# A change to a kernel

A Trainium2 kernel in raw Bass. Each change is traced through the code before it is run; then its result is given, and at the end why.

## The inputs

From the reference program:

~~~python
D_MODEL = 1024
BATCH = 1
SEQ = 1024
DEPTH = 1
DEC_BATCH = 8
DEC_SEQ = 1
PAST_LEN = 512
PAGE_SIZE = 128
N_META = 16
N_HEADS = 16
N_KV_HEADS = 4
HEAD_DIM = 64
ATTN_WIDTH = N_HEADS * HEAD_DIM
IDX_HEADS = 4
IDX_DIM = 64
TOP_K_MAX = 256
Q_BLOCK = 128
D_INNER = 2 * D_MODEL
SSD_HEAD_DIM = 64
SSD_HEADS = D_INNER // SSD_HEAD_DIM
SSD_GROUPS = 4
HEADS_PER_GROUP = SSD_HEADS // SSD_GROUPS
D_STATE = 128
CONV_W = 4
CONV_DIM = D_INNER + 2 * SSD_GROUPS * D_STATE
CHUNK = 128
D_FF = ((8 * D_MODEL // 3 + 127) // 128) * 128
EPS = 1e-6
IN_SPLITS = (ATTN_WIDTH, N_KV_HEADS * HEAD_DIM, N_KV_HEADS * HEAD_DIM, IDX_HEADS * IDX_DIM, IDX_DIM, IDX_HEADS,
             D_INNER, CONV_DIM, SSD_HEADS, D_MODEL, D_MODEL)
IN_COLS = sum(IN_SPLITS)
kernel_name = "hybrid_dsa_ssd_macaron_step"
~~~

The reference program's inputs, by name, type and shape:

~~~text
x_prompt: float32 [1, 1024, 1024]
x_sample: float32 [8, 1, 1024]
cache_k: float32 [1, 40, 128, 4, 64]
cache_v: float32 [1, 40, 128, 4, 64]
cache_kidx: float32 [1, 40, 128, 64]
state_ssm: float32 [1, 8, 32, 64, 128]
state_conv: float32 [1, 8, 3, 3072]
page_table: int32 [8, 4]
meta_tokens: float32 [16, 1024]
g_ffn1: float32 [1, 1024]
w_ffn1_gate: float32 [1, 1024, 2816]
w_ffn1_up: float32 [1, 1024, 2816]
w_ffn1_down: float32 [1, 2816, 1024]
g_mix: float32 [1, 1024]
w_in: float32 [1, 1024, 9060]
g_q: float32 [1, 64]
g_k: float32 [1, 64]
conv_w: float32 [1, 4, 3072]
conv_b: float32 [1, 3072]
dt_bias: float32 [1, 32]
a_log: float32 [1, 32]
d_skip: float32 [1, 32]
g_ssd_norm: float32 [1, 2048]
w_attn_out: float32 [1, 1024, 1024]
w_ssd_out: float32 [1, 2048, 1024]
w_o: float32 [1, 1024, 1024]
g_ffn2: float32 [1, 1024]
w_ffn2_gate: float32 [1, 1024, 2816]
w_ffn2_up: float32 [1, 1024, 2816]
w_ffn2_down: float32 [1, 2816, 1024]
~~~

## The kernel

This version passes the check below. Parts that the changes do not touch are left out, as marked.

~~~python
from contextlib import ExitStack
import concourse.bass as bass
from concourse import mybir
ALU = mybir.AluOpType
ACT = mybir.ActivationFunctionType
F32 = mybir.dt.float32
F32R = mybir.dt.float32r
BF16 = mybir.dt.bfloat16
I32 = mybir.dt.int32
U32 = mybir.dt.uint32
AX_X = mybir.AxisListType.X
P = 128
D = 1024
KD = D // P
META, SEQ, NS = 16, 1024, 8
L = META + SEQ
T = L + NS
NT = (L + P - 1) // P
LAST = L - (NT - 1) * P
CH = [(0, 352), (352, 352), (704, T - 704)]
HD, NH, NKV = 64, 16, 4
TOPK = min(256, L // 4)
# ... lines 23 to 25 left out
DI, DSTATE, SH, SG = 2048, 128, 32, 4
CONVD = DI + 2 * SG * DSTATE
DFF = 2816
NF = DFF // P
# ... lines 30 to 33 left out
FFN_TILES = 3 * NF
N_IN = 16 + 16 + 8 + 8 + 24
TILE_FFN1 = 0
TILE_IN = FFN_TILES
TILE_AO = TILE_IN + N_IN
TILE_SO = TILE_AO + 8
TILE_WO = TILE_SO + 16
TILE_FFN2 = TILE_WO + 8
ORD_FFN1 = 0
ORD_IN = NF
ORD_AO = ORD_IN + N_IN // 2
ORD_SO = ORD_AO + 4
ORD_WO = ORD_SO + 8
ORD_FFN2 = ORD_WO + 4
class Chain:
    def __init__(self, eng, sem):
        self.eng, self.sem, self.n = eng, sem, 0
    def step(self, ins):
        ins.then_inc(self.sem, 1)
        self.n = self.n + 1
        return ins
    def run(self, ins):
        self.step(ins)
        self.settle()
    def settle(self):
        self.eng.wait_ge(self.sem, self.n)
def build(nc, A, O):
    ctx = ExitStack()
    with ctx:
        ctx.enter_context(nc.allow_non_contiguous_dma(reason="small parameter vectors"))
        def sem(name):
            return ctx.enter_context(nc.semaphore(name))
        BASE = 16512
        top = {}
        def at(name, shape, dt=F32, off=0):
            return nc.alloc_sbuf_tensor_at(name, shape, dt, offset=off)
        class Region:
            def __init__(self, off, size):
                self.off, self.end, self.cur = off, off + size, off
            def take(self, name, shape, dt=F32):
                n = 1
                for s in shape[1:]:
                    n *= s
                n = (n * (2 if dt == BF16 else 4) + 31) // 32 * 32
                t = at(name, shape, dt, self.cur)
                self.cur += n
                assert self.cur <= self.end, (name, self.cur - self.end)
                return t
        XB = KD * T * 4
        r = Region(BASE, 229344 - BASE)
        hhi = r.take("hhi", [P, KD, T], F32R)
        hlo = r.take("hlo", [P, KD, T], F32R)
        R1 = r.cur
        X = r.take("X", [P, KD, T])
        wraw = r.take("wraw", [P, 2, 1024])
        WHI = r.cur
        whi = r.take("whi", [P, 2, 1024], F32R)
        wlo = r.take("wlo", [P, 2, 1024], F32R)
        ident = r.take("ident", [P, P])
        ones = r.take("ones", [P, P])
# ... lines 94 to 107 left out
        eps = r.take("eps", [P, 1])
# ... lines 109 to 115 left out
        qis = r.take("qis", [P, 2, NS])
        kxs = r.take("kxs", [P, NS])
        kis = r.take("kis", [NS, 68])
        ksam = r.take("ksam", [NS, 256])
# ... lines 120 to 128 stand in the diff
        wlod = at("wlod", [P, 2, 1024], F32R, AR + 8192)
        XIN = a.cur
        hidhi = a.take("hidhi", [P, 2, T], F32R)
        hidlo = a.take("hidlo", [P, 2, T], F32R)
        sg = a.take("sg", [P, T])
        hidf = a.take("hidf", [P, T])
        xin = Region(XIN, AEND - XIN).take("xin", [P, NT, D])
        qT = at("qT", [P, KD, T], F32, R1)
        a = Region(AR, AEND - AR)
# ... lines 138 to 159 left out
        SOFF = {t: sum(WID[2:t]) for t in range(2, NT)}
# ... lines 161 to 210 left out
        setA = ctx.enter_context(nc.psum_tensor("setA", [P, 3, 512], F32))
        setB = ctx.enter_context(nc.psum_tensor("setB", [P, 3, 512], F32))
        bankC = ctx.enter_context(nc.psum_tensor("bankC", [P, 512], F32))
        bankD = ctx.enter_context(nc.psum_tensor("bankD", [P, 512], F32))
        SETS = [setA, setB]
        CD = [bankC, bankD]
# ... lines 217 to 223 stand in the diff
        raw_loaded = [sem("raw_loaded0"), sem("raw_loaded1")]
        w_hi = sem("w_hi")
        w_split = sem("w_split")
        gemm_done = [sem("gemm_doneA"), sem("gemm_doneB")]
        gemm_evac = [sem("gemm_evacA"), sem("gemm_evacB")]
        sq_done = sem("sq_done")
# ... lines 230 to 235 stand in the diff
        down_evac = sem("down_evac")
        x_spilled = sem("x_spilled")
        outs_done = sem("outs_done")
        N_OUT = [0]
        def store(eng, dst, src):
            N_OUT[0] += 1
            return eng.dma_start(dst, src).then_inc(outs_done, 16)
# ... lines 243 to 248 left out
        def load_tile(sp, n, half, slot, src, first=False):
            if not first:
                sp.wait_ge(w_split, n - 1)
            dst = dst_cols(slot) if len(src.shape) == 3 else wraw[:, slot, :]
            sp.dma_start(dst, src).then_inc(raw_loaded[slot], 16)
        def split_tile(pool, n, half, slot, used=None, hi=None, lo=None):
            hi, lo = (whi, wlo) if hi is None else (hi, lo)
            pool.wait_ge(raw_loaded[slot], half * 16 + 16)
# ... lines 257 to 261 left out
            pool.tensor_tensor(lo[:, slot, :], wraw[:, slot, :], hi[:, slot, :].bitcast(F32),
                               ALU.subtract).then_inc(w_split, 1)
        def products(pe, out, w1, w2, r1, r2, start, stop):
            pe.matmul(out, w1, r1, start=start, stop=False)
            pe.matmul(out, w1, r2, start=False, stop=False)
            return pe.matmul(out, w2, r1, start=False, stop=stop)
        def gemm_tile(pe, n, q, slot, ready=None, free=True, hh=None, hl=None):
            hh, hl = (hhi, hlo) if hh is None else (hh, hl)
            pe.wait_ge(w_split, n + 1)
            for c, (o, w) in enumerate(CH):
                if ready is not None:
                    pe.wait_ge(ready[0], ready[1] + c + 1)
                if free:
                    pe.wait_ge(gemm_evac[slot], 3 * (q - 1) + c + 1)
                for k in range(KD):
                    mm = products(pe, SETS[slot][:, c, 0:w], whi[:, slot, bass.ts(k, P)],
# ... lines 278 to 283 stand in the diff
                ch.run(pool.memset(t[tuple(slice(None) for _ in t.shape)], val))
            ch.run(pool.iota(piota[:, :], pattern=[[0, 1]], base=0, channel_multiplier=1))
            ch.run(pool.affine_select(out=ident[:, :], in_=ident[:, :], compare_op=ALU.not_equal, fill=1.0,
                                       base=0, pattern=[[-1, P]], channel_multiplier=1))
            for h in range(2):
                ch.run(pool.memset(blk[h * HD:(h + 1) * HD, h * HD:(h + 1) * HD], 1.0))
                ch.run(pool.memset(hm[h * HD:(h + 1) * HD, h:h + 1], 1.0))
            ch.run(pool.affine_select(out=tri[:, :], in_=tri[:, :], compare_op=ALU.is_ge, fill=0.0,
# ... lines 292 to 299 left out
        PARAMS = []
        for t, name in ((g1, "g_ffn1"), (gm, "g_mix"), (g2, "g_ffn2")):
            PARAMS.append((t[:, :], A[name][0].rearrange("(k p) -> p k", p=P)))
        for h in range(2):
            hs = slice(h * HD, (h + 1) * HD)
            PARAMS.append((gq[hs, :], A["g_q"][0].rearrange("(p a) -> p a", a=1)))
            PARAMS.append((gk[hs, :], A["g_k"][0].rearrange("(p a) -> p a", a=1)))
            PARAMS.append((dsk[hs, :], A["d_skip"][0].rearrange("(k h) -> h k", h=2)[h].partition_broadcast(HD)))
        for j in range(4):
            PARAMS.append((cw[:, :, j], A["conv_w"][0, j].rearrange("(k p) -> p k", p=P)))
        PARAMS.append((cb[:, :], A["conv_b"][0].rearrange("(k p) -> p k", p=P)))
        PARAMS.append((gssd[:, :], A["g_ssd_norm"][0].rearrange("(k p) -> p k", p=P)))
        PARAMS.append((dtb[:, :], A["dt_bias"][0].rearrange("(p a) -> p a", a=1)))
        PARAMS.append((nega[:, :], A["a_log"][0].rearrange("(p a) -> p a", a=1)))
# ... lines 314 to 352 stand in the diff
                      (A["w_ffn2_gate"], A["w_ffn2_up"], A["w_ffn2_down"])
            return g[0], u[0], d[0]
        def sp_ffn(sp, f):
            g, u, d = ffn_tiles(f)
            n0 = TILE_FFN1 if f == 0 else TILE_FFN2
            for j in range(4):
                load_tile(sp, n0 + j, 0, j % 2, col_tile([g, u][j % 2], (j // 2) * P), first=n0 + j < 2)
# ... lines 360 to 379 left out
            return n // 2 + 16
        def pool_ffn(pool, f):
            n0, q0 = (TILE_FFN1, ORD_FFN1) if f == 0 else (TILE_FFN2, ORD_FFN2)
# ... lines 383 to 389 stand in the diff
                    prev = [(gemm_done[slot], i * 6 + 3 * (q0 + 2)), (gemm_done[0], i * 6 + (3 * (q0 + 1) + 1)),
                            (gemm_done[slot], i * 6 + 3 * (q0 + 3))][j // 2]
                    parts = (whid, wlod) if j // 2 == 1 else (None, None)
                    split_tile(pool, i * 6 + (n0 + 4 + j), i * 3 + raw_count(n0 + 4 + j), slot, prev, *parts)
            n = n0 + FFN_TILES - 2
            for j in range(2):
                split_tile(pool, n + j, raw_count(n + j), j, (gemm_done[0], 6 * (NI - 1) + 3 * (q0 + 1) + 1), whid, wlod)
        def pe_down(pe, f, n, i, last_ready):
            pe.wait_ge(w_split, n + 2)
            pe.wait_ge(hid_ready, last_ready)
            for m in range(KD):
                for c, (o, w) in enumerate(CH):
                    u = 3 * m + c
                    if u >= 2:
                        pe.wait_ge(down_evac, i * 24 + (f * 24 * NI + u - 1))
                    for j in range(2):
# ... lines 406 to 416 stand in the diff
                    gemm_tile(pe, n + j, q, j)
# ... lines 418 to 424 stand in the diff
                if not isinstance(k, int) or k > 0:
                    act.wait_ge(hid_mult, (k - 1) * 3 + (f * 3 * NF + c + 1))
                act.activation(sg[:, o:o + w], setA[:, c, 0:w], ACT.Silu).then_inc(gemm_evac[0], 1)
        def act_ffn(act, f):
            q0 = ORD_FFN1 if f == 0 else ORD_FFN2
            for k in range(2):
                act_gate(act, f, q0 + k, k)
# ... lines 432 to 434 left out
        def dve_hidden(v, f, q, k, j, hch):
            for c, (o, w) in enumerate(CH):
                v.wait_ge(gemm_done[1], q * 3 + c + 1)
                v.wait_ge(gemm_evac[0], q * 3 + c + 1)
                v.tensor_tensor(hidf[:, o:o + w], sg[:, o:o + w], setB[:, c, 0:w], ALU.mult)\
                    .then_inc(hid_mult, 1)
                v.wait_ge(hid_mult, k * 3 + (f * 3 * NF + c + 1))
                v.tensor_copy(hidhi[:, j, o:o + w], hidf[:, o:o + w]).then_inc(gemm_evac[1], 1)
                v.wait_ge(gemm_evac[1], q * 3 + c + 1)
                v.tensor_tensor(hidlo[:, j, o:o + w], hidf[:, o:o + w], hidhi[:, j, o:o + w].bitcast(F32),
                                ALU.subtract).then_inc(hid_ready, 1)
        def dve_down(v, f, i):
            for m in range(KD):
                for c, (o, w) in enumerate(CH):
                    u = 3 * m + c
# ... lines 450 to 456 stand in the diff
            with v.Fori(0, NI - 1) as i:
# ... lines 458 to 465 stand in the diff
        idx_done, idx_relu, idx_acc, sc_masked, mb_ready = (
            sem(n) for n in ("idx_done", "idx_relu", "idx_acc", "sc_masked", "mb_ready"))
        topk_step = sem("topk_step")
# ... lines 469 to 476 left out
        NORM_UNITS = [(t, k, c) for t, k in HEADS[6:] for c in range(3)]
# ... lines 478 to 485 left out
        def sp_in(sp):
            n = TILE_IN
            for j in range(16):
                src = head_src(j)
                if isinstance(src, int):
                    load_tile(sp, n + j, 0, j % 2, col_tile(w_in, src))
                else:
                    sp.wait_ge(w_split, n + j - 1)
# ... lines 494 to 501 left out
        def pool_in(pool, ch):
# ... lines 503 to 520 left out
                                   pattern=[[-1, w]], channel_multiplier=1).then_inc(sc_masked, 1)
            pool_rest(pool, TILE_IN + 18, ORD_IN + 9, (N_IN - 18) // 2)
        def pool_rest(pool, n0, q0, pairs):
            with pool.Fori(0, pairs) as i:
# ... lines 525 to 533 stand in the diff
                o, w = (t * P, QROWS[t]) if t < NT else (L, NS)
                if t >= 2:
                    pe.wait_ge(tok_evac, t - 1)
                pe.transpose(CD[t % 2][0:w, 0:68], kiwi[0:68, o:o + w], ident[0:68, 0:68])
                for k in range(2):
                    mm = pe.transpose(CD[t % 2][0:w, P + k * P:2 * P + k * P], vT[:, k, o:o + w], ident[:, :])
                mm.then_inc(tok_done, 1)
            pe.wait_ge(tok_evac, NT + 1)
            for u, (src, k, c) in enumerate(NORM_UNITS):
# ... lines 543 to 546 left out
                pe.matmul(CD[u % 2][:, 0:w], blk[:, :], nsq[:, u % 2, 0:w], start=True, stop=True).then_inc(nss_done, 1)
            pe.wait_ge(tok_evac, NT + 2)
            for u, (t, h) in enumerate(IDX_UNITS):
# ... lines 550 to 553 left out
                for j in range((WID[t] + 511) // 512):
                    n = min(512, WID[t] - 512 * j)
                    mm = pe.matmul(SETS[u % 2][0:qn, j, 0:n], qiT[hs, h // 2, t * P:t * P + qn],
                                   ki2[hs, 512 * j:512 * j + n], start=True, stop=True)
                mm.then_inc(idx_done, 1)
            pe.wait_ge(idx_relu, len(IDX_UNITS))
            with pe.Fori(0, (N_IN - 16) // 2) as i:
# ... lines 561 to 572 stand in the diff
                        .then_inc(gemm_evac[j % 2], 1)
            act.wait_ge(tok_evac, NT + 1)
            full = (NT - 1) * P
            def token_stores(dst, src, f):
                yield dst[0:full, :].rearrange("(t p) f -> p t f", p=P), src[:, 0:NT - 1, 0:f]
                yield dst[full:L, :], src[0:LAST, NT - 1, 0:f]
# ... lines 579 to 584 left out
            def square(u):
                src, k, c = NORM_UNITS[u]
# ... lines 587 to 589 left out
                act.activation(nsq[:, u % 2, 0:w], src[:, k, o:o + w], ACT.Square).then_inc(nsq_done, 1)
            square(0)
            for u, (src, k, c) in enumerate(NORM_UNITS):
# ... lines 593 to 598 left out
                act.activation(nrt[:, u % 2, 0:w], CD[u % 2][:, 0:w], ACT.Sqrt, bias=eps[:, 0:1],
                               scale=1.0 / HD).then_inc(nrt_done, 1)
# ... lines 601 to 618 left out
            def raw(i, j, first):
                if not first:
                    act.wait_ge(conv_done, i * 2 + (j - 1))
                for c, (o, w) in enumerate(CH):
                    act.wait_ge(gemm_done[j], i * 3 + (3 * q + c + 1))
                    act.activation(xraw[:, j, 4 + o:4 + o + w], SETS[j][:, c, 0:w], ACT.Identity)\
                        .then_inc(gemm_evac[j], 1)
            def out(i, j):
# ... lines 627 to 629 left out
                act.dma_start(xcD[bass.ds(i * 256 + j * P, P), 0:L], cv[:, j, 0:L]).then_inc(conv_out[j], 16)
# ... lines 631 to 639 left out
        def spill_tile_pair(act, dst, func, q, m, i, first):
            for j in range(2):
                if not first:
                    act.wait_ge(spill_out[j], m * 16)
                for c, (o, w) in enumerate(CH):
                    act.wait_ge(gemm_done[j], q * 3 + c + 1)
                    act.activation(spill[:, j, o:o + w], SETS[j][:, c, 0:w], func).then_inc(gemm_evac[j], 1)
# ... lines 647 to 653 stand in the diff
                kd = kit[0:w, t, :] if t < NT else kis[:, :]
                vd = vtok[0:w, t, :] if t < NT else vsam[:, :]
                v.tensor_copy(kd, CD[t % 2][0:w, 0:68])
                v.tensor_copy(vd, CD[t % 2][0:w, P:3 * P]).then_inc(tok_evac, 1)
# ... lines 658 to 678 left out
            for u, (t, h) in enumerate(IDX_UNITS):
                qn, w = QROWS[t], WID[t]
                v.wait_ge(idx_relu, u + 1)
                dst = sc[0:qn, SOFF[t]:SOFF[t] + w]
                if h == 0:
                    v.tensor_scalar(dst, relu[0:qn, u % 2, 0:w], wi9[0:qn, t, 0:1], None, ALU.mult).then_inc(idx_acc, 1)
                else:
                    v.wait_ge(idx_acc, u)
                    v.scalar_tensor_tensor(dst, relu[0:qn, u % 2, 0:w], wi9[0:qn, t, h:h + 1], dst,
                                           ALU.mult, ALU.add).then_inc(idx_acc, 1)
            v.wait_ge(kit_stored, 32)
            rounds = TOPK // 8
            def rounds_of(t, n, first):
                s_ = sc[0:QROWS[t], SOFF[t]:SOFF[t] + WID[t]]
                t8 = top8[0:QROWS[t], :]
                for k in range(n):
                    v.max(t8, s_).then_inc(topk_step, 1)
                    v.wait_ge(topk_step, first * 2 + (2 * k + 1))
                    v.tensor_copy(held[0:QROWS[t], :], t8[:, 0:1])
                    v.match_replace(s_, t8, s_, TAKEN).then_inc(topk_step, 1)
                    v.wait_ge(topk_step, first * 2 + (2 * k + 2))
# ... lines 700 to 719 left out
            def conv(i, j, first):
                b = i * 2 + j
                v.wait_ge(gemm_evac[j], i * 3 + 3 * (q + 1))
# ... lines 723 to 726 left out
                v.tensor_scalar(out, xraw[:, j, 1:1 + L], cw[:, bass.ds(b, 1), 0], cb[:, bass.ds(b, 1)],
                                ALU.mult, ALU.add).then_inc(conv_step, 1)
                v.tensor_copy(rtail[:, bass.ds(b, 1), :], xraw[:, j:j + 1, 4 + T - 24:4 + T])
                for tap in range(1, 4):
                    v.wait_ge(conv_step, n + tap)
                    ins = v.scalar_tensor_tensor(out, xraw[:, j, 1 + tap:1 + tap + L], cw[:, bass.ds(b, 1), tap],
                                                 out, ALU.mult, ALU.add)
                    ins.then_inc(conv_step if tap < 3 else conv_done, 1)
# ... lines 735 to 746 left out
        def phase_over(eng, i):
            eng.drain().then_inc(over[i], 1)
            eng.wait_ge(over[i], 5)
# ... lines 750 to 784 left out
        def pool_attn(pool, ch):
            phase_over(pool, 0)
            pool.wait_ge(pidx_ready, 2)
            for dst, cache, f in ((kg, "cache_k", 256), (vg, "cache_v", 256), (kidxg, "cache_kidx", HD)):
                src = A[cache][0]
                src = src.rearrange("n s h d -> (n s) (h d)") if f == 256 else src.rearrange("n s d -> (n s) d")
# ... lines 791 to 931 left out
        def act_attn(act):
# ... lines 933 to 937 left out
            for t in range(NT + 1):
                w = QROWS[t] if t < NT else NS
                act.wait_ge(kt_done, t + 1)
                dst = kout[0:w, t, :] if t < NT else ksam[:, :]
                act.activation(dst, CD[t % 2][0:w, 0:256], ACT.Identity).then_inc(kt_evac, 1)
            for u, (t, pos) in enumerate(AU):
# ... lines 944 to 948 left out
                act.activation(pr[0:qn, u % 2, 0:w], smx[0:qn, u % 2, 0:w], ACT.Exp, bias=nmax[0:qn, u % 2:u % 2 + 1],
                               scale=-1.0, accum_out=lsum[0:qn, u % 2:u % 2 + 1]).then_inc(exp_done, 1)
# ... lines 951 to 974 left out
        def dve_attn(v, ch):
# ... lines 976 to 1029 left out
            for b in range(NS):
                for c in range(2):
                    r0 = b * NH + c * 8
                    ins = v.tensor_tensor(qzz[:, 2 * b + c, r0:r0 + 8].rearrange("p (g h) -> p g h", h=2),
# ... lines 1034 to 1059 left out
            n0 = 2 * (TOPK // 8) * (NT - 2)
# ... lines 1061 to 1135 left out
        def dve_convtail(v):
# ... lines 1137 to 1144 left out
            for j, x_ in enumerate(taps):
                dst = xcs if j == 0 else ctmp
# ... lines 1147 to 1154 left out
        GW = DI // SG
# ... lines 1156 to 1221 left out
        def sp_ssd(sp):
            def load(c, slot):
                o, w = tok0(c)
                ts = bass.ds(o, w)
# ... lines 1226 to 1230 left out
            def step(c, slot, used, nxt):
                o, w = tok0(c)
                sp.wait_ge(norm_ready, c * NXB + NXB)
                sp.dma_start(sD.rearrange("(b p) t -> p b t", p=P)[:, :, bass.ds(o, w)], y2[:, slot, :, 0:w])\
                    .then_inc(s_stored[slot], 16)
# ... lines 1236 to 1259 left out
        def pe_ssd(pe):
# ... lines 1261 to 1286 left out
            def step(c, slot, used, nxt):
                w = width(c)
                for g in range(SG):
                    s = g % 2
                    n = following(c, g, nxt)
                    if n is not None:
                        front(n[0], n[1], slot_of(c, g, slot), used if g < SG - 1 or slot == 0 else used + 1)
                    two = before(c, g, 2)
                    if two is not None:
                        ssq(*two)
                    wait_u(pe, m_ready, c, g, 0)
                    wait_u(pe, ce_ready, c, g, 0)
                    wait_u(pe, h_added, c, g, SG)
                    wait_u(pe, y2_ready, c, g, 2)
                    for e in range(HG):
                        out = SETS[s][(e % 2) * HD:(e % 2 + 1) * HD, 0, (e // 2) * P:(e // 2) * P + w]
                        pe.matmul(out, xdt[0:w, s, e * HD:(e + 1) * HD], es[0:w, s, e, 0:w], start=True, stop=False)
                        mm = pe.matmul(out, hT[:, (HG * g + e) * HD:(HG * g + e + 1) * HD], ce[:, s, e, 0:w],
                                       start=False, stop=True)
                    mm.then_inc(y_done, 1)
                    wait_u(pe, xw_ready, c, g, 0)
                    wait_u(pe, h_added, c, g, 2)
                    pe.matmul(SETS[s][:, 1, :], btok[0:w, s, :], xw[0:w, s, :], start=True, stop=True).then_inc(st_done, 1)
# ... lines 1310 to 1324 left out
        def act_ssd(act):
# ... lines 1326 to 1352 left out
            def ssq_copy(c, g, slot):
# ... lines 1354 to 1358 left out
                if g == SG - 1:
                    act.wait_ge(ssq_copied, c * 4 + 4)
                    act.activation(ss4[:, slot, :, 0:w], ss4[:, slot, :, 0:w], ACT.Sqrt, bias=eps[:, 0:1],
                                   scale=1.0 / GW).then_inc(root_done, 1)
            def step(c, slot, used, nxt):
                w = width(c)
                for g in range(SG):
                    s = g % 2
                    n = following(c, g, nxt)
                    if n is not None:
                        exps(n[0], n[1], slot_of(c, g, slot), used if g < SG - 1 or slot == 0 else used + 1)
                    two, one = before(c, g, 2), before(c, g, 1)
                    if two is not None:
                        ssq_copy(*two, slot if g >= 2 else 1 - slot)
                    if one is not None:
                        square(*one, slot if g >= 1 else 1 - slot)
# ... lines 1375 to 1381 left out
        def pool_ssd(pool, ch):
# ... lines 1383 to 1399 left out
            def step(c, slot, used, nxt):
                for g in range(SG):
                    n = following(c, g, nxt)
                    if n is not None:
                        scaled(n[0], n[1], slot_of(c, g, slot))
                    hh_ = hT[:, g * GW:(g + 1) * GW].rearrange("p (e q) -> p e q", e=HG)
                    wait_u(pool, y_done, c, g, 0)
                    pool.tensor_tensor(hh_, hh_, cd[:, slot, HG * g:HG * g + HG].unsqueeze(2).to_broadcast([P, HG, HD]),
                                       ALU.mult).then_inc(hc_done, 1)
# ... lines 1409 to 1411 left out
        def dve_ssd(v, ch):
# ... lines 1413 to 1439 left out
            def seg(c, g, slot, used):
# ... lines 1441 to 1448 left out
                for e in range(HG):
                    h = HG * g + e
                    ins = v.tensor_scalar(es[0:w, s, e, 0:w], abc[0:w, slot, h, 0:w], tc[0:w, slot, SH + h:SH + h + 1],
# ... lines 1452 to 1469 left out
            def gate(c, g, slot, used):
# ... lines 1471 to 1474 left out
                for m in range(GB):
                    b = GB * g + m
                    ins = v.scalar_tensor_tensor(y2[:, slot, b, 0:w], xc[:, slot, b, 0:w], dsk[:, b:b + 1],
# ... lines 1478 to 1488 left out
            def norm(c, slot):
# ... lines 1490 to 1492 left out
                v.reciprocal(ss4[:, slot, :, 0:w], ss4[:, slot, :, 0:w]).then_inc(rstd_ready, 1)
# ... lines 1494 to 1497 left out
            def step(c, slot, used, nxt):
                for g in range(SG):
                    n = following(c, g, nxt)
                    ns = slot_of(c, g, slot)
                    if n is not None:
                        seg(n[0], n[1], ns, used if g < SG - 1 or slot == 0 else used + 1)
                    one = before(c, g, 1)
                    if one is not None:
                        gate(*one, slot if g else 1 - slot, used if g or slot == 1 else used - 1)
                        state(*one)
                    if n is not None:
                        weights(n[0], n[1], ns)
                    if g == 2 and not (isinstance(c, int) and c == 0):
                        norm(c - 1, 1 - slot)
# ... lines 1512 to 1541 left out
        xre = at("xre", [P, KD, T], F32, AR)
# ... lines 1543 to 1560 left out
        def sp_tail(sp):
            ao = A["w_attn_out"][0].rearrange("(c h g p) n -> c h p g n", c=2, h=2, g=4)
            def load_ao(m):
                sp.wait_ge(w_split, TILE_AO + m - 1)
# ... lines 1565 to 1609 left out
            sp.dma_start(sraw[:, :, :], sD[0:D, :].rearrange("(k p) t -> p k t", p=P)).then_inc(sraw_loaded, 16)
# ... lines 1611 to 1614 left out
            sp.dma_start(sraw[:, :, :], sD[D:2 * D, :].rearrange("(k p) t -> p k t", p=P)).then_inc(sraw_loaded, 16)
# ... lines 1616 to 1622 left out
            for m in range(KD):
                load_tile(sp, TILE_SO + KD + m, 0, m % 2, col_tile(so[D:2 * D, :], m * P))
                if m == 1:
                    sp.wait_ge(part_ready, 9)
                    sp.dma_start(xre[:, :, :], xD.rearrange("(k p) t -> p k t", p=P)).then_inc(sraw_loaded, 16)
# ... lines 1628 to 1664 left out
        def pe_tail(pe):
# ... lines 1666 to 1670 left out
            for m in range(KD):
                gemm_tile(pe, TILE_AO + m, ORD_AO + m // 2, m % 2, ready=(part_ready, 0) if m == 0 else None)
            pe.wait_ge(smp_dve, 2)
            pe.matmul(bankC[:, 0:NXB * NS], ones[:, :], ysr[:, :, :].rearrange("p k b -> p (k b)"),
                      start=True, stop=True).then_inc(ys_ss, 1)
            for s in (1, 2, 3):
# ... lines 1677 to 1686 stand in the diff
                o, _, w = trow(t)
                if t >= 2:
                    pe.wait_ge(y_evac[0], t - 1)
                    pe.wait_ge(y_evac[1], t - 1)
                for k in range(KD):
                    mm = pe.transpose(SETS[t % 2][0:w, k // 4, k % 4 * P:(k % 4 + 1) * P], X[:, k, o:o + w], ident[:, :])
                mm.then_inc(y_T, 1)
        def act_part(act, s, src, ready):
            for c, (o, w) in enumerate(CH):
                act.wait_ge(ready[0], ready[1] + ready[2] * c)
                if s:
                    act.wait_ge(gemm_done[1], 3 * (PART_ORD[s] - 1) + c + 1)
                act.activation(hhi[:, :, o:o + w], src[:, :, o:o + w], ACT.Identity).then_inc(part_hi, 1)
        def dve_part(v, s, src):
            for c, (o, w) in enumerate(CH):
                v.wait_ge(part_hi, 3 * s + c + 1)
                v.tensor_tensor(hlo[:, :, o:o + w], src[:, :, o:o + w], hhi[:, :, o:o + w].bitcast(F32),
                                ALU.subtract).then_inc(part_ready, 1)
        def act_tail(act):
# ... lines 1706 to 1709 left out
            for i in range(KD):
# ... lines 1711 to 1714 left out
                for k in range(NXB):
                    ins = act.activation(hn[:, s, k, :], h0[:, s, k, :], ACT.Identity, scale=smb[:, 1, k, b:b + 1])
                ins.then_inc(h0_decayed, 1)
                for c, (o, w) in enumerate(CH):
                    act.wait_ge(gemm_done[s], 3 * (ORD_AO + i // 2) + c + 1)
                    act.activation(mixed[:, i, o:o + w], SETS[s][:, c, 0:w], ACT.Identity).then_inc(gemm_evac[s], 1)
            act.wait_ge(ys_ss, 2)
            act.activation(rss[:, :, :], rss[:, :, :], ACT.Sqrt, bias=eps[:, 0:1], scale=1.0 / GW).then_inc(smp_act, 1)
            act_part(act, 1, sraw, (sraw_loaded, 16, 0))
            for i in range(KD):
                for c, (o, w) in enumerate(CH):
                    act.wait_ge(gemm_done[i % 2], 3 * (ORD_SO + i // 2) + c + 1)
                    act.activation(acc[:, i, o:o + w], SETS[i % 2][:, c, 0:w], ACT.Identity)\
# ... lines 1728 to 1735 stand in the diff
        def y_copy(eng, half):
            for t in range(NT):
                _, _, w = trow(t)
                s = t % 2
                eng.wait_ge(y_T, t + 1)
                if t >= 2:
                    eng.wait_ge(y_stored[s], 16 * (t // 2))
                dst, src = yout[0:w, s, half * 512:(half + 1) * 512], SETS[s][0:w, half, :]
                ins = eng.tensor_copy(dst, src) if half == 0 else eng.activation(dst, src, ACT.Identity)
                ins.then_inc(y_evac[half], 1)
        def dve_tail(v, ch):
            dve_part(v, 0, qT)
            for half in range(2):
                v.wait_ge(bct_done, half + 1)
                v.tensor_copy(bct[:, half * 512:(half + 1) * 512], CD[half][0:NS, :]).then_inc(bct_evac, 1)
            v.wait_ge(smp_loaded, 96)
            v.tensor_tensor(smb[:, 0, :, :], smb[:, 0, :, :], xss[:, 0:NXB, :], ALU.mult).then_inc(smp_dve, 1)
            for b in range(NS):
# ... lines 1754 to 1757 left out
                v.tensor_tensor(hn[:, s, :, :], hn[:, s, :, :], bx[:, s, :, :], ALU.add).then_inc(hn_ready, 1)
# ... lines 1759 to 1764 left out
                v.tensor_reduce(ys[:, :, b], h0[:, s, :, :], AX_X, ALU.add).then_inc(ys_done, 1)
# ... lines 1766 to 1772 left out
            v.tensor_reduce(rss[:, :, :], bankC[:, 0:NXB * NS].rearrange("p (g k b) -> p g b k", g=SG, b=NS), AX_X,
                            ALU.add).then_inc(ys_ss, 1)
# ... lines 1775 to 1783 left out
            for m in range(KD):
                s = m % 2
                for c, (o, w) in enumerate(CH):
                    cs = slice(o, o + w)
                    v.wait_ge(gates_loaded[c], 32 * m + 32)
                    v.tensor_tensor(mixed[:, m, cs], mixed[:, m, cs], gates[:, c, 0, 0:w], ALU.mult)
                    v.wait_ge(gemm_done[s], 3 * (PART_ORD[2] + m // 2) + c + 1)
                    v.tensor_tensor(acc[:, m, cs], acc[:, m, cs], SETS[s][:, c, 0:w], ALU.add).then_inc(gemm_evac[s], 1)
                    v.wait_ge(gemm_evac[s], 3 * (PART_ORD[2] + m // 2) + c + 1)
                    ch.run(v.tensor_tensor(acc[:, m, cs], acc[:, m, cs], gates[:, c, 1, 0:w], ALU.mult))
# ... lines 1794 to 1808 stand in the diff
        def _(sp):
            sp.dma_start(xin[0:META, 0, :], A["meta_tokens"]).then_inc(x_loaded[0], 16)
            sp.dma_start(xin[META:P, 0, :], A["x_prompt"][0, 0:P - META, :]).then_inc(x_loaded[0], 16)
# ... lines 1812 to 1829 left out
            pool_ssd(pool, ch)
            pool_tail(pool, ch)
        @block.tensor
# ... lines 1833 to 1838 stand in the diff
                    u = 2 * t + half
                    if u >= 2:
                        pe.wait_ge(xT_evac, u - 1)
                    for k in range(4):
# ... lines 1843 to 1849 stand in the diff
            pe_attn(pe)
            pe_ssd(pe)
            pe_tail(pe)
        @block.scalar
# ... lines 1854 to 1860 stand in the diff
            act_convtail(act)
            act_attn(act)
            act_ssd(act)
            act_tail(act)
        @block.vector
        def _(v):
            ch = Chain(v, dve_seq)
            for t in range(NT):
                o, _, w = trow(t)
                for half in range(2):
# ... lines 1871 to 1879 stand in the diff
            dve_ssd(v, ch)
            dve_tail(v, ch)
            v.wait_ge(conv_out[0], 16 * 12)
# ... lines 1883 to 1893 left out
def kernel(**inputs):
# ... lines 1895 to 1898 left out
    arrays, ins, outs = {}, {}, {}
    for name in _INS:
        a = np.ascontiguousarray(inputs[name])
        arrays["in_" + name] = a
        ins[name] = nc.dram_tensor("in_" + name, a.shape, mybir.dt.from_np(a.dtype), kind="ExternalInput").ap()
    for name, shape in _OUTS:
        outs[name] = nc.dram_tensor("out_" + name, shape, F32, kind="ExternalOutput").ap()
# ... lines 1906 to 1908 left out
~~~

## The check

Each version is built for the chip and then run in the instruction-level simulator with its race detector on. The run must end, and the outputs must be finite and agree with the reference within bounds. A version can fail by a data race, a semaphore race, a deadlock, NaN or inf, wrong values, a read of memory that it has not written, or a refusal by the build. The simulator fills memory that was never written with NaN and refuses most reads of bytes that still belong to an earlier tile.

## Change 1, to the kernel above

~~~diff
--- before.py
+++ after.py
@@ -120,9 +120,9 @@
         vsam = r.take("vsam", [NS, 256])
         AR = r.cur
         AEND = r.end
-        a = Region(AR, AEND - AR)
-        sq = a.take("sq", [P, KD, 352])
-        hf = a.take("hf", [P, KD, 352])
+        sq = at("sq", [P, KD, T], F32, BASE)
+        hf = at("hf", [P, KD, T], F32, BASE + XB)
+        a = Region(AR + 22528, AEND - AR - 22528)
         rt = a.take("rt", [P, 3, 352])
         rs = a.take("rs", [P, 3, 352])
         whid = at("whid", [P, 2, 1024], F32R, AR)
@@ -217,7 +217,7 @@
         const_ready = sem("const_ready")
         pool_seq = sem("pool_seq")
         dve_seq = sem("dve_seq")
-        params_loaded = sem("params_loaded")
+        params_loaded, g1_loaded = sem("params_loaded"), sem("g1_loaded")
         x_loaded = [sem(f"x_loaded{i}") for i in range(3)]
         xT_done = sem("xT_done")
         xT_evac = sem("xT_evac")
@@ -230,6 +230,7 @@
         ss_done = sem("ss_done")
         rt_done = sem("rt_done")
         h_ready = sem("h_ready")
+        hf_done, hr_done = sem("hf_done"), sem("hr_done")
         hid_mult = sem("hid_mult")
         hid_ready = sem("hid_ready")
         down_done = sem("down_done")
@@ -278,6 +279,20 @@
                                   wlo[:, slot, bass.ts(k, P)], hh[:, k, o:o + w], hl[:, k, o:o + w],
                                   k == 0, k == KD - 1)
                 mm.then_inc(gemm_done[slot], 1)
+        def gemm_pair(pe, n, q, ready, between=None):
+            pe.wait_ge(w_split, n + 2)
+            for c, (o, w) in enumerate(CH):
+                if ready is not None:
+                    pe.wait_ge(ready[0], ready[1] + c + 1)
+                for j in range(2):
+                    if q:
+                        pe.wait_ge(gemm_evac[j], 3 * (q - 1) + c + 1)
+                    for k in range(KD):
+                        mm = products(pe, SETS[j][:, c, 0:w], whi[:, j, bass.ts(k, P)], wlo[:, j, bass.ts(k, P)],
+                                      hhi[:, k, o:o + w], hlo[:, k, o:o + w], k == 0, k == KD - 1)
+                    mm.then_inc(gemm_done[j], 1)
+                if between is not None:
+                    between(c)
         def pool_consts(pool, ch):
             for t, val in ((ident, 0.0), (ones, 1.0), (blk, 0.0), (tri, 1.0), (delta8, 0.0), (hm, 0.0), (rep, 1.0),
                            (eps, EPS)):
@@ -314,39 +329,71 @@
         PARAMS.append((ptab[:, :], A["page_table"].rearrange("b n -> (b n)").partition_broadcast(P)))
         N_PARAMS = len(PARAMS)
         def act_params(act):
-            for dst, src in PARAMS:
+            act.dma_start(*PARAMS[0]).then_inc(g1_loaded, 16)
+            for dst, src in PARAMS[1:]:
                 act.dma_start(dst, src).then_inc(params_loaded, 16)
         NORMG = [g1, gm, g2]
+        def x_complete(eng, r, c):
+            if r == 0:
+                eng.wait_ge(xT_evac, 6 * c + 6)
+            elif r == 1:
+                eng.wait_ge(down_evac, 24 * (NI - 1) + KD * (c + 1))
+            else:
+                for j in range(2):
+                    eng.wait_ge(gemm_evac[j], 3 * (ORD_FFN2 - 1) + c + 1)
+        def act_square(act, r, c):
+            o, w = CH[c]
+            x_complete(act, r, c)
+            act.activation(sq[:, :, o:o + w], X[:, :, o:o + w], ACT.Square).then_inc(sq_done, 1)
+        def act_root(act, r, c):
+            w = CH[c][1]
+            act.wait_ge(ss_done, 3 * r + c + 1)
+            act.activation(rt[:, c, 0:w], setB[:, c, 0:w], ACT.Sqrt, bias=eps[:, 0:1], scale=1.0 / D).then_inc(rt_done, 1)
+        def act_round(act, r, c):
+            o, w = CH[c]
+            for half in range(2):
+                ks = slice(4 * half, 4 * half + 4)
+                act.wait_ge(hf_done, 6 * r + 2 * c + half + 1)
+                act.activation(hhi[:, ks, o:o + w], hf[:, ks, o:o + w], ACT.Identity).then_inc(hr_done, 1)
         def act_norm(act, r):
-            for c, (o, w) in enumerate(CH):
-                if c:
-                    act.wait_ge(ss_done, 3 * r + c)
-                act.activation(sq[:, :, 0:w], X[:, :, o:o + w], ACT.Square).then_inc(sq_done, 1)
-                act.wait_ge(ss_done, 3 * r + c + 1)
-                act.activation(rt[:, c, 0:w], CD[c % 2][:, 0:w], ACT.Sqrt, bias=eps[:, 0:1],
-                               scale=1.0 / D).then_inc(rt_done, 1)
-        def pe_norm(pe, r):
-            for c, (o, w) in enumerate(CH):
-                pe.wait_ge(sq_done, 3 * r + c + 1)
-                if c == 2:
-                    pe.wait_ge(rt_done, 3 * r + 1)
+            act_square(act, r, 0)
+            act_square(act, r, 1)
+            act_root(act, r, 0)
+            act_round(act, r, 0)
+            act_square(act, r, 2)
+            act_root(act, r, 1)
+            act_round(act, r, 1)
+            act_root(act, r, 2)
+            act_round(act, r, 2)
+        def pe_sumsq(pe, r, c):
+            o, w = CH[c]
+            pe.wait_ge(sq_done, 3 * r + c + 1)
+            for k in range(KD):
+                mm = pe.matmul(setB[:, c, 0:w], ones[:, :], sq[:, k, o:o + w], start=k == 0, stop=k == KD - 1)
+            mm.then_inc(ss_done, 1)
+        def dve_recip(v, r, c, ch):
+            w = CH[c][1]
+            v.wait_ge(rt_done, 3 * r + c + 1)
+            ch.run(v.reciprocal(rs[:, c, 0:w], rt[:, c, 0:w]))
+        def dve_scale(v, r, c, k):
+            o, w = CH[c]
+            ins = v.scalar_tensor_tensor(hf[:, k, o:o + w], X[:, k, o:o + w], NORMG[r][:, k:k + 1], rs[:, c, 0:w],
+                                         ALU.mult, ALU.mult)
+            if k % 4 == 3:
+                ins.then_inc(hf_done, 1)
+        def dve_low(v, r, c):
+            o, w = CH[c]
+            for half in range(2):
+                ks = slice(4 * half, 4 * half + 4)
+                v.wait_ge(hr_done, 6 * r + 2 * c + half + 1)
+                ins = v.tensor_tensor(hlo[:, ks, o:o + w], hf[:, ks, o:o + w], hhi[:, ks, o:o + w].bitcast(F32), ALU.subtract)
+            ins.then_inc(h_ready, 1)
+        def dve_norm(v, r, ch, first=0):
+            for c in range(first, 3):
+                dve_recip(v, r, c, ch)
                 for k in range(KD):
-                    mm = pe.matmul(CD[c % 2][:, 0:w], ones[:, :], sq[:, k, 0:w], start=k == 0, stop=k == KD - 1)
-                mm.then_inc(ss_done, 1)
-        def dve_norm(v, r, ch):
-            for c, (o, w) in enumerate(CH):
-                v.wait_ge(rt_done, 3 * r + c + 1)
-                ch.step(v.reciprocal(rs[:, c, 0:w], rt[:, c, 0:w]))
-                ch.settle()
-                for k in range(KD):
-                    ch.step(v.scalar_tensor_tensor(hf[:, k, 0:w], X[:, k, o:o + w], NORMG[r][:, k:k + 1],
-                                                   rs[:, c, 0:w], ALU.mult, ALU.mult))
-                ch.settle()
-                ch.step(v.tensor_copy(hhi[:, :, o:o + w], hf[:, :, 0:w]))
-                ch.settle()
-                v.tensor_tensor(hlo[:, :, o:o + w], hf[:, :, 0:w], hhi[:, :, o:o + w].bitcast(F32),
-                                ALU.subtract).then_inc(h_ready, 1)
-            v.wait_ge(h_ready, 3 * r + 3)
+                    dve_scale(v, r, c, k)
+                dve_low(v, r, c)
         NI = NF // 2
         def ffn_tiles(f):
             g, u, d = (A["w_ffn1_gate"], A["w_ffn1_up"], A["w_ffn1_down"]) if f == 0 else \
@@ -383,7 +430,8 @@
             for j in range(4):
                 q = q0 + j // 2
                 split_tile(pool, n0 + j, raw_count(n0 + j), j % 2, (gemm_done[j % 2], 3 * q) if q else None)
-            pool.wait_ge(h_ready, 3 * (0 if f == 0 else 2) + 3)
+            if f == 1:
+                pool.wait_ge(h_ready, 9)
             with pool.Fori(0, NI - 1) as i:
                 for j in range(6):
                     slot = j % 2
@@ -406,11 +454,27 @@
                         mm = products(pe, CD[u % 2][:, 0:w], whid[:, j, bass.ts(m, P)], wlod[:, j, bass.ts(m, P)],
                                       hidhi[:, j, o:o + w], hidlo[:, j, o:o + w], j == 0, j == 1)
                     mm.then_inc(down_done, 1)
+        def pe_down_last(pe, f, n, last_ready):
+            pe.wait_ge(w_split, n + 2)
+            pe.wait_ge(hid_ready, last_ready)
+            for c, (o, w) in enumerate(CH):
+                for m in range(KD):
+                    u = KD * c + m
+                    if u >= 2:
+                        pe.wait_ge(down_evac, 24 * (NI - 1) + (f * 24 * NI + u - 1))
+                    for j in range(2):
+                        mm = products(pe, CD[u % 2][:, 0:w], whid[:, j, bass.ts(m, P)], wlod[:, j, bass.ts(m, P)],
+                                      hidhi[:, j, o:o + w], hidlo[:, j, o:o + w], j == 0, j == 1)
+                    mm.then_inc(down_done, 1)
+                if f == 0 and c:
+                    if c == 1:
+                        pe.wait_ge(gemm_evac[1], 3 * ORD_IN)
+                    pe_sumsq(pe, 1, c - 1)
         def pe_ffn(pe, f):
             n0, q0, r = (TILE_FFN1, ORD_FFN1, 0) if f == 0 else (TILE_FFN2, ORD_FFN2, 2)
-            for j in range(4):
-                gemm_tile(pe, n0 + j, q0 + j // 2, j % 2, ready=(h_ready, 3 * r) if j == 0 else None,
-                               free=q0 + j // 2 > 0)
+            gemm_pair(pe, n0, q0, (h_ready, 3 * r), (lambda c: pe_sumsq(pe, r, 2) if c == 0 else None))
+            for j in range(2, 4):
+                gemm_tile(pe, n0 + j, q0 + j // 2, j % 2)
             with pe.Fori(0, NI - 1) as i:
                 n, q = n0 + 4 + i * 6, q0 + 2 + i * 2
                 for j in range(2):
@@ -418,7 +482,7 @@
                 pe_down(pe, f, n + 2, i, i * 6 + (f * 3 * NF + 6))
                 for j in range(2):
                     gemm_tile(pe, n + 4 + j, q + 1, j)
-            pe_down(pe, f, n0 + FFN_TILES - 2, NI - 1, (f + 1) * 3 * NF)
+            pe_down_last(pe, f, n0 + FFN_TILES - 2, (f + 1) * 3 * NF)
         def act_gate(act, f, q, k):
             for c, (o, w) in enumerate(CH):
                 act.wait_ge(gemm_done[0], q * 3 + c + 1)
@@ -450,7 +514,7 @@
                     v.wait_ge(down_done, i * 24 + (f * 24 * NI + u + 1))
                     v.scalar_tensor_tensor(X[:, m, o:o + w], CD[u % 2][:, 0:w], 0.5, X[:, m, o:o + w],
                                            ALU.mult, ALU.add).then_inc(down_evac, 1)
-        def dve_ffn(v, f):
+        def dve_ffn(v, f, ch):
             q0 = ORD_FFN1 if f == 0 else ORD_FFN2
             for k in range(2):
                 dve_hidden(v, f, q0 + k, k, k, None)
@@ -458,8 +522,18 @@
                 dve_down(v, f, i)
                 for k in range(2):
                     dve_hidden(v, f, q0 + 2 + k + i * 2, i * 2 + (2 + k), k, None)
-            dve_down(v, f, NI - 1)
-            v.wait_ge(down_evac, f * 24 * NI + 24 * NI)
+            for c, (o, w) in enumerate(CH):
+                for m in range(KD):
+                    u = KD * c + m
+                    v.wait_ge(down_done, 24 * (NI - 1) + (f * 24 * NI + u + 1))
+                    if f == 0 and c == 2:
+                        if m == 0:
+                            dve_recip(v, 1, 0, ch)
+                        dve_scale(v, 1, 0, m)
+                    v.scalar_tensor_tensor(X[:, m, o:o + w], CD[u % 2][:, 0:w], 0.5, X[:, m, o:o + w],
+                                           ALU.mult, ALU.add).then_inc(down_evac, 1)
+            if f == 0:
+                dve_low(v, 1, 0)
         w_in = A["w_in"][0]
         nsq_done, nss_done, nrt_done, qk_ready = (sem(n) for n in ("nsq_done", "nss_done", "nrt_done", "qk_ready"))
         tok_done, tok_evac, kit_stored = (sem(n) for n in ("tok_done", "tok_evac", "kit_stored"))
@@ -525,9 +599,9 @@
                 for j in range(2):
                     split_tile(pool, i * 2 + (n0 + j), i + raw_count(n0 + 0) , j, (gemm_done[j], i * 3 + 3 * q0))
         def pe_in(pe):
-            pe_norm(pe, 1)
-            for j in range(16):
-                gemm_tile(pe, TILE_IN + j, ORD_IN + j // 2, j % 2, ready=(h_ready, 3) if j == 0 else None)
+            gemm_pair(pe, TILE_IN, ORD_IN, (h_ready, 3), (lambda c: pe_sumsq(pe, 1, 2) if c == 0 else None))
+            for j in range(2, 16):
+                gemm_tile(pe, TILE_IN + j, ORD_IN + j // 2, j % 2)
             pe.wait_ge(gemm_evac[0], 3 * (ORD_IN + 8))
             pe.wait_ge(gemm_evac[1], 3 * (ORD_IN + 8))
             for t in range(NT + 1):
@@ -561,12 +635,13 @@
                 for j in range(2):
                     gemm_tile(pe, i * 2 + (TILE_IN + 16 + j), i + (ORD_IN + 8), j)
         def act_in(act):
+            act_norm(act, 1)
             act.wait_ge(down_evac, 24 * NI)
             act.dma_start(xD.rearrange("(k p) t -> p k t", p=P), X[:, :, :]).then_inc(x_spilled, 16)
-            act_norm(act, 1)
-            act.wait_ge(x_spilled, 16)
             for j, (dst, k) in enumerate(HEADS):
                 rows = SH if dst is dtT else P
+                if j == 8:
+                    act.wait_ge(x_spilled, 16)
                 for c, (o, w) in enumerate(CH):
                     act.wait_ge(gemm_done[j % 2], 3 * (ORD_IN + j // 2) + c + 1)
                     act.activation(flat(dst, k)[0:rows, o:o + w], SETS[j % 2][0:rows, c, 0:w], ACT.Identity)\
@@ -647,7 +722,7 @@
                 act.wait_ge(gemm_evac[j], q * 3 + 3)
                 act.dma_start(dst[bass.ds(i * 256 + j * P, P), :], spill[:, j, :]).then_inc(spill_out[j], 16)
         def dve_in(v, ch):
-            dve_norm(v, 1, ch)
+            dve_norm(v, 1, ch, 1)
             for t in range(NT + 1):
                 w = QROWS[t] if t < NT else NS
                 v.wait_ge(tok_done, t + 1)
@@ -1677,10 +1752,10 @@
                 n, q = (TILE_AO + 8 * s, PART_ORD[s])
                 for m in range(2):
                     gemm_tile(pe, n + m, q, m, ready=(part_ready, 3 * s) if m == 0 else None)
-                with pe.Fori(0, 3) as i:
+                with pe.Fori(0, 3 if s < 3 else 2) as i:
                     for j in range(2):
                         gemm_tile(pe, i * 2 + (n + 2 + j), i + (q + 1), j)
-            pe_norm(pe, 2)
+            gemm_pair(pe, TILE_FFN2 - 2, ORD_FFN2 - 1, None, (lambda c: pe_sumsq(pe, 2, c - 1) if c else None))
             pe_ffn(pe, 1)
             pe.wait_ge(down_evac, 48 * NI)
             for t in range(NT):
@@ -1728,8 +1803,6 @@
                         .then_inc(gemm_evac[i % 2], 1)
             act_part(act, 2, sraw, (sraw_loaded, 32, 0))
             act_part(act, 3, mixed, (mix_ready, 3 * (KD - 1) + 1, 1))
-            for j in range(2):
-                act.wait_ge(gemm_evac[j], 3 * ORD_FFN2)
             act_norm(act, 2)
             act_ffn(act, 1)
             y_copy(act, 1)
@@ -1794,15 +1867,24 @@
                     v.tensor_tensor(mixed[:, m, cs], mixed[:, m, cs], acc[:, m, cs], ALU.add).then_inc(mix_ready, 1)
             dve_part(v, 3, mixed)
             v.wait_ge(sraw_loaded, 48)
-            for m in range(KD):
-                for c, (o, w) in enumerate(CH):
-                    v.wait_ge(gemm_done[m % 2], 3 * (ORD_WO + m // 2) + c + 1)
-                    v.tensor_tensor(X[:, m, o:o + w], xre[:, m, o:o + w], SETS[m % 2][:, c, 0:w], ALU.add)\
-                        .then_inc(gemm_evac[m % 2], 1)
-            for j in range(2):
-                v.wait_ge(gemm_evac[j], 3 * ORD_FFN2)
-            dve_norm(v, 2, ch)
-            dve_ffn(v, 1)
+            def residual(m, c):
+                o, w = CH[c]
+                v.wait_ge(gemm_done[m % 2], 3 * (ORD_WO + m // 2) + c + 1)
+                v.tensor_tensor(X[:, m, o:o + w], xre[:, m, o:o + w], SETS[m % 2][:, c, 0:w], ALU.add)\
+                    .then_inc(gemm_evac[m % 2], 1)
+            for m in range(KD - 2):
+                for c in range(3):
+                    residual(m, c)
+            for c in range(3):
+                if c == 2:
+                    dve_recip(v, 2, 0, ch)
+                    for k in range(KD):
+                        dve_scale(v, 2, 0, k)
+                for m in range(KD - 2, KD):
+                    residual(m, c)
+            dve_low(v, 2, 0)
+            dve_norm(v, 2, ch, 1)
+            dve_ffn(v, 1, ch)
             y_copy(v, 0)
         block = ctx.enter_context(nc.Block())
         @block.sync
@@ -1833,6 +1915,8 @@
         def _(pe):
             pe.wait_ge(const_ready, 1)
             for t in range(NT):
+                if t == 6:
+                    pe_sumsq(pe, 0, 0)
                 o, _, w = trow(t)
                 pe.wait_ge(x_loaded[t // 3], 48 if 3 <= t < 6 else 64)
                 for half in range(2):
@@ -1843,7 +1927,7 @@
                         mm = pe.transpose(CD[half][:, k * P:k * P + w], xin[0:w, t, (4 * half + k) * P:(4 * half + k + 1) * P],
                                           ident[0:w, 0:w])
                     mm.then_inc(xT_done, 1)
-            pe_norm(pe, 0)
+            pe_sumsq(pe, 0, 1)
             pe_ffn(pe, 0)
             pe_in(pe)
             pe_convtail(pe)
@@ -1854,7 +1938,6 @@
         def _(act):
             act_params(act)
             act.wait_ge(const_ready, 1)
-            act.wait_ge(xT_evac, 2 * NT)
             act_norm(act, 0)
             act_ffn(act, 0)
             act_in(act)
@@ -1871,9 +1954,10 @@
                     v.wait_ge(xT_done, 2 * t + half + 1)
                     v.tensor_copy(X[:, 4 * half:4 * half + 4, o:o + w],
                                   CD[half][:, :].rearrange("p (k n) -> p k n", k=4)[:, :, 0:w]).then_inc(xT_evac, 1)
-            v.wait_ge(params_loaded, 16 * N_PARAMS)
+            v.wait_ge(g1_loaded, 16)
             dve_norm(v, 0, ch)
-            dve_ffn(v, 0)
+            v.wait_ge(params_loaded, 16 * (N_PARAMS - 1))
+            dve_ffn(v, 0, ch)
             dve_in(v, ch)
             dve_convtail(v)
             dve_attn(v, ch)
~~~

### Trace

**Step 1. The hunks in order.**
- `sq`, `hf` become full-width [P, KD, T] aliases at BASE and BASE+XB, which are the bytes of `hhi` and `hlo`. `a` begins at AR+22528 with `rt`, then `rs`.
- `g1_loaded`, `hf_done`, `hr_done` are new.
- `gemm_pair` does two tiles chunk-major, with a hook.
- Norm is cut into square, root, round, sumsq (now in `setB` bank c), recip, scale, low.
- Pool's `h_ready` wait stays only for f=1.
- `pe_down_last` and the DVE's last down pass go chunk-major, interleaved with norm 1.
- - `pe_in` and `dve_in` start from a partly done norm, and `act_in` opens with `act_norm(act, 1)`; the `x_spilled` wait moves to j == 8.
- The tail takes the last WO pair through `gemm_pair`, and `residual` is interleaved with norm 2.
- The start puts `pe_sumsq(pe, 0, 0)` at t == 6; the DVE waits on `g1_loaded` first.

**Step 2. Layout.** T = 1048, XB = 8·1048·4 = 33536. Old `sq` and `hf` took 11264 bytes each, so AR+22528 keeps `rt` where it stood. `rt` is 3·352·4 = 4224 bytes, AR+22528 to AR+26752. `rs` is AR+26752 to AR+30976. `whid` and `wlod` end at AR+16384. No growth.

**Step 3. Does sq in hhi destroy live data within one norm?** For chunk c, the PE reads `sq`, then `ss_done`, `rt_done`, recip and `hf_done` precede `hhi[:, ks, o:o + w]` being written. `dve_low` writes `hlo` over `hf` at equal addresses, elementwise. `hf_done` counts 6r+2c+half+1, two per chunk, and it rides on k=3 and k=7 of a FIFO engine. The chain holds.

**Step 4. Norm 0.** Chunk 0 needs tiles 0..2, `xT_evac` 6; chunk 1 ends at 704, inside tile 5, 12; chunk 2 needs 18. At t=6 the PE waits `sq_done` 1, reachable from the first three tiles. `gemm_pair` c=0 waits `h_ready` 1, then sumsq(0,2) writes `setB` bank 2; c=2 waits `h_ready` 3, after root 2 has read that bank. ACT's order square 0, square 1, root 0, round 0, square 2, root 1 needs nothing the PE withholds. With the Pool wait gone for f=0, `whid` bytes hold no norm data any more.

**Step 5. Norm 1, deadlock and WAR.** After c=1 the PE waits `gemm_evac[1]` 66, met by 22 hidden passes, then sumsq(1,0) waits `sq_done` 4. ACT gets it at `down_evac` 24·10+8 = 248. The DVE waits `down_done` 257, which the PE reaches after sumsq(1,0), then `rt_done` 4, for which ACT needs `down_evac` 256, already given. No cycle. FFN1 gate and up reads of `hhi` precede the last down products, so `sq` may overwrite it. `dve_scale(v, 1, 0, m)` reads X of chunk 0, completed under ACT's wait. At the last u of each chunk, `down_evac` 24(NI-1)+u-1 guards the CD bank; for u<2, `hid_ready` covers the earlier evacuation.

**Step 6. Norm 1 into the heads.** Sumsq(1,2) follows pair chunk 0 and waits `sq_done` 6, given once `down_evac` is 264 and round(1,0) is done. `h_ready` 5 and 6 follow. `qT` overlays X at R1; whether it is first written at j=8 depends on `HEADS`, which is left out. Ten normed tiles in `HEADS[6:]` leave room for two k tiles at 6 and 7, but this is not shown.

**Step 7. Parameters.** The first DMA goes to `g1_loaded`, leaving 16·(N_PARAMS-1), and the printed wait agrees. Any other waiter is in left-out lines.

**Step 8. Tail, PE side.** For s=3 the first pair plus two trips cover m=0..5, and `gemm_pair(pe, TILE_FFN2 - 2, ORD_FFN2 - 1, ...)` covers 6 and 7. Sumsq(2,0) reuses `setB` bank 0 after ACT saw both `gemm_evac` reach 3(ORD_FFN2-1)+1. At that point chunk 0 of `hhi` and `hlo` has no reader left, so square(2,0) is safe. The DVE's `dve_recip(v, 2, 0, ch)` waits `rt_done` 7; ACT needs chunk 1 residuals for square(2,1), already issued. No deadlock.

**Step 9. Tail, scratch bytes.** `xre = at("xre", [P, KD, T], F32, AR)` spans AR to AR+33536, so it lies over `rt` and `rs`. Before, both were written only after every residual, through the removed `gemm_evac` waits of 3·ORD_FFN2. Do early root and recip now hit unread residual bytes?
- Root(2,0) writes `rt[:, 0]`, AR+22528 to 23936. Row m=5 of `xre` is 20960 to 25152, all consumed before chunk 0 of m=6. Harmless.
- Recip(2,0) writes `rs[:, 0, 0:352]`, AR+26752 to 28160. Row m=6 starts at 6·4192 = 25152. Its chunk 1 is 26560 to 27968, already read. Its chunk 2 starts at 25152+704·4 = 27968 and ends at 29344.

The ranges meet in 27968 to 28160: 192 bytes, 48 columns, 704..751 of block m=6. The DVE's own order in the c == 2 trip is `dve_recip(v, 2, 0, ch)`, eight scales, then `residual(6, 2)`, which reads `xre[:, m, o:o + w]`. So these 48 columns receive the reciprocal RMS of tokens 304..351 in place of the saved residual, on all 128 partitions. Nothing printed reloads `xre` between.

**Step 10. Is this caught as a race instead?** Recip and residual(6,2) run on one engine, and `ch.run` waits for the recip to complete. Earlier reads of those bytes, residual(6,1), were counted in `gemm_evac[0]`, which ACT waited on before root(2,0) and thus before `rt_done`. The xre DMA is covered by `sraw_loaded` 48. Everything is ordered, the values are finite and the bytes are written. Row m=7 chunk 2 starts at 32160, beyond `rs`. Root(2,1) writes 23936 to 25344, touching row 6 columns 0..47, but comes after square(2,2), so after all residuals.

**Step 11. FFN2 leftovers.** Pool writes `whid` only after `h_ready` 9, past every `xre` read. `sg` and `hidhi` begin at AR+30976 and are written after norm 2. Sound.

**Step 12. Weighing.** The certain fault is step 9, on every schedule: X for channels 768..895 at tokens 704..751 loses its residual stream, and the y output takes it directly as well as through FFN2. The error is of the size of the activations themselves. Unseen items (`HEADS` order, other parameter waiters) are only possible faults. The forecast is a run that ends without a race and returns finite, wrong values.

Verdict before the run: it gives wrong values (chance of passing: 4 in 100).

### Result

The version read memory that it had not written, or went out of bounds.

~~~text
RuntimeError: Attempt to read data for sbuf tensor xre_185 (id: 142) accessed memory that's potentially conflicting with
  - rs_87 (line 69, 
~~~

## Trying a fix

Step 9 found it: `xre_185` (id 142) is read by `residual(6, 2)` after `rs_87` overwrote 192 of its bytes; line 69 belongs to `rs_87`, and the message breaks off there. The early recip must follow that read's completion; reordering keeps the layout and the overlap with `residual(7, 2)`.

~~~diff
--- before.py
+++ after.py
@@ -1877,10 +1877,11 @@
                     residual(m, c)
             for c in range(3):
-                if c == 2:
-                    dve_recip(v, 2, 0, ch)
-                    for k in range(KD):
-                        dve_scale(v, 2, 0, k)
                 for m in range(KD - 2, KD):
                     residual(m, c)
+                    if c == 2 and m == KD - 2:
+                        v.wait_ge(gemm_evac[0], 3 * ORD_FFN2)
+                        dve_recip(v, 2, 0, ch)
+                        for k in range(KD):
+                            dve_scale(v, 2, 0, k)
             dve_low(v, 2, 0)
             dve_norm(v, 2, ch, 1)
~~~

`residual(6, 2)` is the last evacuation of slot 0, so the wait for 3·ORD_FFN2 covers its read before `rs` is written. Row 7 chunk 2 begins at 32160, past `rs`. The PE reaches chunk 2 without the recip, so no cycle appears, and FFN2's later increments follow `h_ready`. A second fault in the rest of norm 2 or FFN2, hidden so far, is the main risk; a pass is likely. Chance of passing: 85 in 100.

The patched version passed the check.

The run confirms that recip after `residual(6, 2)` removes the refused read; the patched version was not run on a chip. The patch cures the fault. The recip and eight scales now wait for tile 6's chunk 2, giving up part of the interleaving. No run tested the added wait alone. "the overlap with `residual(7, 2)`" is false: both are DVE work in order; the overlap is with the PE's tile 7. Moving `rt` and `rs` to AR+16384 would likely serve too, left-out aliases permitting.

## Why change 1 failed

The rule is the check's own: most reads under one tensor's name are refused when their bytes were last written under another's. It applies because `xre` and `rs` are separate tensors at overlapping addresses.

In the passing kernel the same overlap was harmless, because all residual additions and the `gemm_evac` waits of `3 * ORD_FFN2` came before `dve_norm(v, 2, ch)`. By the code's own addresses a chip would add reciprocals in place of 48 residual columns, giving wrong values (not run).

The trace in hindsight. Step 9 found the real cause, with byte ranges that recount correctly, and the patched version bears it out. The wrong turn is step 12's forecast of a run that ends with wrong values, drawn from step 10's "Everything is ordered, the values are finite and the bytes are written". That sentence asked only whether the bytes had been written, not under which name, so it missed that the run stops at the read, before any output is compared. Step 11 also misplaces `sg`: only `hidhi` begins at AR+30976, and `sg` begins 16768 bytes later, at AR+47744. Its conclusion is unaffected.

To carry over. When a write is moved ahead of the last reads of a tensor that shares its bytes, compare byte ranges row by row. If a read under one name follows a write to the same bytes under another, with no write under its own name between, expect this checker, which refuses most such reads, to refuse it before wrong values can be compared.
